# A change to a kernel

A Trainium2 kernel in raw Bass. Each change is traced through the code before it is run; then its result is given, and at the end why.

## The inputs

From the reference program:

~~~python
D_MODEL = 1024
BATCH = 1
SEQ = 256
DEPTH = 2
GRID_W = 64
A_HEADS = 4
A_DH = 64
B_HEADS = 8
B_DH = 64
NA_MAX_ROWS = 8
NA_COLS = 16
T5_BUCKETS = 32
T5_MAX_DIST = 128
Q_BLOCK = 128
C_HEADS = 4
C_DK = 128
C_DV = 256
C_GATE_RANK = 16
C_GATE_NORM = 16.0
C_CHUNK = 64
N_GROUPS = 4
EXP_PER_GROUP = 8
N_EXPERTS = N_GROUPS * EXP_PER_GROUP
TOP_K_IN_GROUP = 2
D_EXPERT = 512
EPS = 1e-6
MIX_WIDTH = A_HEADS * 2 * A_DH + B_HEADS * B_DH
EV_IN = 3 * A_HEADS * 2 * A_DH + 3 * B_HEADS * B_DH
OD_SIZES = (C_HEADS * C_DK, C_HEADS * C_DK, C_HEADS * C_DV, C_HEADS * C_DV, C_GATE_RANK, C_GATE_RANK)
OD_IN = sum(OD_SIZES)
N_EVEN = (DEPTH + 1) // 2
N_ODD = DEPTH // 2
kernel_name = "hybrid_diffattn_natten_gla_hmoe"
_drawn_inputs = setup_inputs
def setup_inputs(seed: int = 0) -> dict:
    key = jax.random.key(seed)
    ks = jax.random.split(key, 26)
    nrm = lambda k, shape, scale: jax.random.normal(k, shape, jnp.float32) * scale
    gain = lambda k, shape: 1.0 + nrm(k, shape, 0.02)
    return {
        'x': nrm(ks[0], (BATCH, SEQ, D_MODEL), 1.0),
        't5_bias': nrm(ks[1], (T5_BUCKETS, A_HEADS), 0.5),
        'norm_mix': gain(ks[2], (DEPTH, D_MODEL)),
        'norm_ffn': gain(ks[3], (DEPTH, D_MODEL)),
        'norm_final': gain(ks[4], (D_MODEL,)),
        'ev_w_in': nrm(ks[5], (N_EVEN, D_MODEL, EV_IN), D_MODEL ** -0.5),
        'ev_lambda': nrm(ks[6], (N_EVEN, 4, A_DH), 0.1),
        'ev_subln': gain(ks[7], (N_EVEN, 2 * A_DH)),
        'ev_rpb': nrm(ks[8], (N_EVEN, B_HEADS, 2 * NA_MAX_ROWS - 1, 2 * NA_COLS - 1), 0.5),
        'ev_w_out': nrm(ks[9], (N_EVEN, MIX_WIDTH, D_MODEL), MIX_WIDTH ** -0.5),
        'od_w_in': nrm(ks[10], (N_ODD, D_MODEL, OD_IN), D_MODEL ** -0.5),
        'od_w_gk_fwd': nrm(ks[11], (N_ODD, C_GATE_RANK, C_HEADS * C_DK), C_GATE_RANK ** -0.5),
        'od_b_gk_fwd': nrm(ks[12], (N_ODD, C_HEADS * C_DK), 0.1),
        'od_w_gk_bwd': nrm(ks[13], (N_ODD, C_GATE_RANK, C_HEADS * C_DK), C_GATE_RANK ** -0.5),
        'od_b_gk_bwd': nrm(ks[14], (N_ODD, C_HEADS * C_DK), 0.1),
        'od_out_norm': gain(ks[15], (N_ODD, C_DV)),
        'od_w_out': nrm(ks[16], (N_ODD, C_HEADS * C_DV, D_MODEL), (C_HEADS * C_DV) ** -0.5),
        'moe_w_grp': nrm(ks[17], (DEPTH, D_MODEL, N_GROUPS), D_MODEL ** -0.5),
        'moe_b_grp': nrm(ks[18], (DEPTH, N_GROUPS), 0.01),
        'moe_w_exp': nrm(ks[19], (DEPTH, D_MODEL, N_EXPERTS), D_MODEL ** -0.5),
        'moe_b_exp': nrm(ks[20], (DEPTH, N_EXPERTS), 0.01),
        'moe_w_gate': nrm(ks[21], (DEPTH, N_EXPERTS, D_MODEL, D_EXPERT), D_MODEL ** -0.5),
        'moe_w_up': nrm(ks[22], (DEPTH, N_EXPERTS, D_MODEL, D_EXPERT), D_MODEL ** -0.5),
        'moe_w_down': nrm(ks[23], (DEPTH, N_EXPERTS, D_EXPERT, D_MODEL), D_EXPERT ** -0.5),
    }
def setup_inputs(seed=0):
    import zlib
    import numpy as np
    out = dict(_drawn_inputs(seed))
    spreads = {}
    factors = {'norm_final': 2.869, 'od_b_gk_fwd': 2.71, 'od_out_norm': 3.193, 'moe_b_exp': 3.342}
    for name, (base, spread) in spreads.items():
        noise = np.random.default_rng([zlib.crc32(name.encode()), seed]).standard_normal(out[name].shape)
        drawn = base * np.exp(spread * noise) if base else spread * noise
        out[name] = __import__('jax').numpy.asarray(drawn.astype(out[name].dtype))
    for name, factor in factors.items():
        out[name] = (out[name] * factor).astype(out[name].dtype)
    return out
~~~

## The kernel

This version passes the check below. Parts that the changes do not touch are left out, as marked.

~~~python
from contextlib import ExitStack
import math
import concourse.bass as bass
import numpy as np
from concourse import mybir
OUTS = ["out"]
P = 128
F32 = mybir.dt.float32
I32 = mybir.dt.int32
ALU = mybir.AluOpType
ACT = mybir.ActivationFunctionType
AX_X = mybir.AxisListType.X
SEQ, D = 256, 1024
# ... lines 14 to 16 left out
HALF = 512
# ... lines 18 to 25 left out
C_HEADS, C_DK, C_DV, C_RANK, C_CHUNK = 4, 128, 256, 16, 64
# ... lines 27 to 31 left out
FT = D_EXPERT // P
QUARTER = D // 4
LAST_PARTS = ((0, 2), (2, 3), (3, 4))
KINDS = ("gate", "up", "down")
LIGHT, LIGHT_SLOTS = 3, 32
HEAVY, HEAVY_SLOTS = 2, 64
ROUND_SLOTS = LIGHT * LIGHT_SLOTS
# ... lines 39 to 54 left out
C_IDENT, C_TRIF, C_TRIB, C_RANKU, C_ONES, C_IOTA, C_CMASK, C_END = np.cumsum(
# ... lines 56 to 85 left out
def distance_rows(t5_bias):
    rel = np.arange(2 * SEQ) - (SEQ - 1)
    half, exact = T5_BUCKETS // 2, T5_BUCKETS // 4
# ... lines 89 to 93 left out
    at = P - 1 + np.arange(3 * P)[None, :] - np.arange(P)[:, None]
    return np.ascontiguousarray(np.asarray(t5_bias)[bucket[at]].transpose(0, 2, 1))
def window_bias(rpb):
# ... lines 97 to 100 left out
    for t in range(TILES):
        for rows, blocks in ((slice(0, EDGE_Q), (2 * t, 2 * t + 1)), (slice(EDGE_Q, P), (2, 1))):
            q = queries[t, rows][:, None]
            k = keys[list(blocks)].ravel()[None, :]
# ... lines 105 to 110 left out
def parameters(a):
    def blocks(g):
# ... lines 113 to 115 left out
    parts = [blocks(mix[0]), ffn[0].reshape(P, KT), blocks(mix[1]), ffn[1].reshape(P, KT), blocks(ffn[0]), blocks(ffn[1]),
             np.broadcast_to(bias, (P, 72)), np.asarray(a["od_out_norm"]).reshape(2, P).T, np.asarray(a["ev_subln"]).reshape(1, P).T]
    return np.ascontiguousarray(np.concatenate(parts, axis=1))
def by_unit(w, columns):
    units = []
    for c in range(IN_UNITS):
        u = w[:, c * HALF:(c + 1) * HALF].reshape(KT, P, 4, P)
        units.append(u.transpose((1, 2, 0, 3) if c in columns else (1, 0, 2, 3)).reshape(P, UNIT))
    return np.stack(units)
def out_units(w):
    return np.ascontiguousarray(w.reshape(2, 4, P, D).transpose(0, 2, 1, 3).reshape(2, P, UNIT))
def low_rank_columns(w):
    out = np.zeros((P, KT, 32 + C_RANK), np.float32)
    for m, at in enumerate((0, 32)):
        out[:, :, at:at + C_RANK] = w[:, 3 * D + m * C_RANK:3 * D + (m + 1) * C_RANK].reshape(KT, P, C_RANK).transpose(1, 0, 2)
    return out.reshape(P, KT * (32 + C_RANK))
def by_quarter(w):
    layers = w.shape[0]
    return np.ascontiguousarray(w.reshape(layers, EXPERTS, P, FT, 4, QUARTER).transpose(0, 1, 2, 4, 3, 5)
                                ).reshape(layers, EXPERTS, P, UNIT)
def build(nc, A, out):
    ctx = ExitStack()
    with ctx:
        def sb(name, shape, dt=F32):
            return ctx.enter_context(nc.sbuf_tensor("sb_" + name, shape, dt))
        def sem(name):
            return ctx.enter_context(nc.semaphore(name))
        ctx.enter_context(nc.allow_non_contiguous_dma(reason="small strided constants"))
        x = sb("x", [P, TILES, D])
# ... lines 145 to 151 stand in the diff
        places = sb("places", [P, TILES, 8], mybir.dt.uint32)
        psum = ctx.enter_context(nc.psum_tensor("psum", [P, 8, HALF], F32))
        unit = [weights[:, u * UNIT:(u + 1) * UNIT] for u in range(IN_UNITS + 3)]
# ... lines 155 to 159 left out
        def carve(n):
            used[0] += n
            assert used[0] <= ARENA, used[0]
            return arena[:, used[0] - n:used[0]]
        ident = cst[:, C_IDENT:C_IDENT + 128]
        tri = [cst[:, C_TRIF:C_TRIF + 128], cst[:, C_TRIB:C_TRIB + 128]]
        before = cst[:, C_RANKU:C_RANKU + 128]
        ones = cst[:, C_ONES:C_ONES + 1].to_broadcast([P, P])
        iota = cst[:, C_IOTA:C_IOTA + 64]
        cmask = cst[:, C_CMASK:C_CMASK + 256].rearrange("p (m i) -> p m i", m=2)
# ... lines 170 to 178 stand in the diff
        params = tiny(PARAMS)
        gain = params[:, 0:4 * KT].rearrange("p (n j) -> p n j", n=4)
        gain_r = params[:, 4 * KT:6 * KT].rearrange("p (l b) -> p l b", l=2)
# ... lines 182 to 184 left out
        lamc = tiny(4)
        warm, warm2, warm3 = tiny(1), tiny(1), tiny(1)
        oss1 = tiny(8)
        orr1 = tiny(8)
        oss = tiny(8)
        oms = tiny(16)
        wr = sb("wr", [P, 2, KT, 36])
        used[0] = 0
        qkT = carve(16 * SEQ).rearrange("p (b t) -> p b t", b=16)
        V0 = carve(TILES * D).rearrange("p (t n) -> p t n", t=TILES)
# ... lines 195 to 197 left out
        sc = carve(2 * HALF).rearrange("p (b n) -> p b n", b=2)
        pr = carve(2 * HALF).rearrange("p (b n) -> p b n", b=2)
        prT = carve(2 * SEQ).rearrange("p (b n) -> p b n", b=2)
        prTB = carve(B_PAIRS * HALF).rearrange("p (v n) -> p v n", v=B_PAIRS)
        dif = carve(2 * SEQ).rearrange("p (b n) -> p b n", b=2)
        mix = hn
        mixT = hT
# ... lines 205 to 210 left out
        Vmid = carve(HALF)
# ... lines 212 to 216 left out
        V1 = carve(TILES * D).rearrange("p (t n) -> p t n", t=TILES)
        sg1 = carve(TILES * D).rearrange("p (t n) -> p t n", t=TILES)
        lg = carve(4 * HALF).rearrange("p (c n) -> p c n", c=4)
        GATE_ROW = 32
# ... lines 221 to 286 left out
        sumsq_done = sem("sumsq_done")
# ... lines 288 to 292 left out
        hT_psum = sem("hT_psum")
        hT_done = sem("hT_done")
        x_half = sem("x_half")
# ... lines 296 to 304 left out
        out_psum = sem("out_psum")
# ... lines 306 to 350 left out
        w_ins = [A["ev_w_in_units"], A["od_w_in_units"]]
        w_outs = [A["ev_w_out_units"], A["od_w_out_units"]]
# ... lines 353 to 358 stand in the diff
            return hT[:, 4 * r:4 * r + 4, t * P:(t + 1) * P]
        PROJ_UNITS = 12
        PAIR_BANKS = (2, 3, 0, 1)
        def head_A(h, t):
            at = (2 * (h % 2) + t) * P
            return psum[:, 6 + h // 2, at:at + P]
        MAIN_COLS = (slice(0, EDGE), slice(GRID_W - EDGE, GRID_W))
        MID_COLS = (slice(EDGE, EDGE + MIDDLE), slice(EDGE + MIDDLE, EDGE + 2 * MIDDLE))
# ... lines 367 to 372 stand in the diff
        OUT_HEADS = (slice(0, 2), slice(2, 3), slice(3, 4))
        def head_values(v, i):
# ... lines 375 to 381 left out
        def _(sp):
            arena_free = ((o_psum, 8 + B_PAIRS), (o1T_done, 4))
            def mixer_weights(layer):
                for c in range(IN_UNITS):
                    if layer == 1:
                        sp.wait_ge(main.used[KINDS[c // 3]], ROUNDS)
                    at = 0
                    if layer == 0 and c == 0:
                        for b in range(2):
                            sp.dma_start(unit[c][:, at:at + D], w_ins[layer][c][:, at:at + D]
                                         ).then_inc(first_full[b], 16)
                            at += D
                    sp.dma_start(unit[c][:, at:UNIT], w_ins[layer][c][:, at:UNIT]).then_inc(in_full[c], 16)
# ... lines 395 to 407 left out
            def gate_weights():
                sp.dma_start(wgf.rearrange("p j c -> p (j c)"), A["od_low_rank"]).then_inc(gates_loaded, 16)
                for m, (w, b) in enumerate((("od_w_gk_fwd", "od_b_gk_fwd"), ("od_w_gk_bwd", "od_b_gk_bwd"))):
                    at = m * GATE_ROW
                    sp.dma_start(wgk[at:at + C_RANK, :], A[w][0]).then_inc(gates_loaded, 16)
                    sp.dma_start(wgk[at + C_RANK:at + C_RANK + 1, :], A[b]).then_inc(gates_loaded, 16)
# ... lines 414 to 422 left out
            def first_round(layer):
# ... lines 424 to 428 left out
                sp.wait_ge(*arena_free[layer])
                for k in range(LIGHT):
# ... lines 431 to 437 stand in the diff
                for part in range(4):
                    if part < 3:
# ... lines 440 to 442 left out
                    rows = slice(part * 2 * HALF, (part + 1) * 2 * HALF)
# ... lines 444 to 447 left out
                for half, (done_sem, count, full) in enumerate(((up_half_used, layer + 1, up_half_full),
                                                                (main.used["up"], layer * ROUNDS + 1, main.full["up"]))):
                    sp.wait_ge(done_sem, count)
                    rows = slice(half * 4 * HALF, (half + 1) * 4 * HALF)
# ... lines 452 to 457 left out
            def later_round(layer, s, n, r, columns=False):
# ... lines 459 to 463 left out
                for kind in KINDS:
                    sp.wait_ge(s.used[kind], n)
                    w = A["moe_w_" + kind][layer]
                    if columns and kind == "up":
                        for half in range(2):
                            at = slice(half * 4 * HALF, (half + 1) * 4 * HALF)
                            for k, e in enumerate(es):
                                src = w[bass.ds(e, 1)].rearrange("e (p j) n -> p (e j n)", p=P)
                                sp.dma_start(unit[SLOT[kind] + k][:, at], src[:, at]).then_inc(last_up[half], 16)
                        continue
                    if columns and kind == "down":
                        for i, (first, end) in enumerate(LAST_PARTS):
                            at = slice(first * FT * QUARTER, end * FT * QUARTER)
                            for k, e in enumerate(es):
                                src = w[bass.ds(e, 1)].rearrange("e p n -> p (e n)")
                                sp.dma_start(unit[SLOT[kind] + k][:, at], src[:, at]).then_inc(last_full[i], 16)
# ... lines 480 to 508 left out
            for t in range(TILES):
                for half in range(2):
                    cols = slice(half * HALF, (half + 1) * HALF)
                    sp.wait_ge(x_done, 2 * t + half + 1)
                    sp.dma_start(out[0, t * P:(t + 1) * P, cols], y[:, t, cols]).then_inc(out_stored, 16)
            sp.wait_ge(out_stored, 16 * TILES * 2)
        @block.gpsimd
        def _(gp):
# ... lines 517 to 523 left out
            for t in range(TILES):
                rows = slice(64 * (1 - t), 64 * (2 - t))
# ... lines 526 to 528 left out
                gp.tensor_copy(Vmid[rows], V0[rows, t, HALF:D]).then_inc(mid_done, 1)
        @block.scalar
        def _(act):
            act.dma_start(ident, A["ident"]).then_inc(ident_loaded, 16)
            act.dma_start(params, A["parameters"]).then_inc(params_loaded, 16)
            act.wait_ge(gp_done, 1)
            def square_sums(n):
                nc.scalar.activation(warm2, warm, ACT.Sqrt).then_inc(act_chain, 1)
                for k, (t, half) in enumerate(halves_in(n)):
                    if n == 0:
# ... lines 539 to 551 stand in the diff
                    for t in range(TILES):
                        square_roots(n, t)
            def square_roots(n, t):
                i = TILES * n + t
                act.wait_ge(ms_done, i + 1)
                nc.scalar.activation(rms[:, i:i + 1], rms[:, i:i + 1], ACT.Sqrt).then_inc(rms_done, 1)
            def scale_late(layer):
                i = TILES * (2 * layer + 1) + 1
                act.wait_ge(inv_late, layer + 1)
                nc.scalar.activation(hn[:, 1].rearrange("p (j c) -> p j c", j=KT), x[:, 1].rearrange("p (c j) -> p j c", j=KT),
                                     ACT.Copy, scale=rrms[:, i:i + 1]).then_inc(late_scaled, 1)
            def mixer0():
                act.wait_ge(hT_done, 4)
# ... lines 565 to 570 left out
                def probs(u):
# ... lines 572 to 574 left out
                    for m in range(2):
                        nc.scalar.activation(pr[:, u % 2, m * SEQ:(m + 1) * SEQ], sc[:, u % 2, m * SEQ:(m + 1) * SEQ],
                                             ACT.Exp, bias=negmax[:, 2 * u + m:2 * u + m + 1],
                                             accum_out=rowsum[:, 2 * u + m:2 * u + m + 1]).then_inc(pr_done, 1)
                def probs_B(v):
# ... lines 580 to 584 left out
                    for g in range(4):
                        at = 16 + 4 * v + g
                        nc.scalar.activation(pr[:, v % 2, g * P:(g + 1) * P], sc[:, v % 2, g * P:(g + 1) * P],
                                             ACT.Exp, bias=negmax[:, at:at + 1],
                                             accum_out=rowsum[:, at:at + 1]).then_inc(pr_done, 1)
                def turned(u):
# ... lines 591 to 622 left out
            def mixer1():
# ... lines 624 to 641 left out
                def squares(h):
                    act.wait_ge(o1_psum, h + 1)
                    for t in range(TILES):
                        nc.scalar.activation(o1[:, t, h * C_DV:(h + 1) * C_DV],
                                             psum[:, 6 + h % 2, t * C_DV:(t + 1) * C_DV], ACT.Square,
                                             accum_out=oss1[:, 4 * t + h:4 * t + h + 1]).then_inc(o1_ss, 1)
# ... lines 648 to 672 left out
            def expert_round(s, n, group=None, rows=ROUND_SLOTS, first=False):
# ... lines 674 to 680 left out
                nc.scalar.activation(ysel[0:rows, 0:HALF], psum[0:rows, 2], ACT.Copy).then_inc(s.y0_done, 1)
# ... lines 682 to 690 left out
            def final_rounds(s, k):
                expert_round(s, k * ROUNDS + HEAVY_ROUND + 1, group=k * MOE_GROUPS + EARLY_GROUPS + 1)
                expert_round(s, k * ROUNDS + LAST)
                if s is main:
                    act.wait_ge(third_psum, k + 1)
                    nc.scalar.activation(ysel[0:ROUND_SLOTS, 2 * QUARTER:3 * QUARTER], psum[0:ROUND_SLOTS, LAST_BANKS[1], 0:QUARTER],
# ... lines 697 to 714 left out
        def _(dve):
            def chained(ins, wait=True, count=[0]):
                count[0] += 1
                ins.then_inc(dve_chain, 1)
                if wait:
                    dve.wait_ge(dve_chain, count[0])
            def unchained(ins):
                chained(ins, False)
            def scale_x(n, t):
                i = TILES * n + t
                chained(nc.vector.tensor_scalar(hn[:, t].rearrange("p (j c) -> p j c", j=KT),
                                                x[:, t].rearrange("p (c j) -> p j c", j=KT), rrms[:, i:i + 1], None,
                                                ALU.mult))
            def inverse(n, t):
# ... lines 729 to 739 stand in the diff
                if n in (0, 2):
                    ins.then_inc(inv_done, 1)
                    dve.wait_ge(inv_done, n + t + 1)
# ... lines 743 to 747 left out
            def final_norm(t):
                i = TILES * 4 + t
                for half in range(2):
                    cols = slice(half * HALF, (half + 1) * HALF)
                    nc.vector.scalar_tensor_tensor(out=y[:, t, cols], in0=x[:, t, cols], scalar=rrms[:, i:i + 1],
                                                   in1=gfin[:, cols], op0=ALU.mult, op1=ALU.mult).then_inc(x_done, 1)
# ... lines 754 to 760 stand in the diff
                                            ALU.mult).then_inc(hT_done, 1)
                for t in range(TILES):
                    inverse(n, t)
# ... lines 764 to 766 left out
            def mixer0():
                def projected(i):
# ... lines 769 to 771 left out
                    if c in (2, 5):
                        by = rrms if c == 2 else rrmsB
                        nc.vector.tensor_scalar(V0[:, half, (c // 3) * HALF:(c // 3 + 1) * HALF], bank,
# ... lines 775 to 783 left out
                    elif c == 3:
                        raw = bank.rearrange("p (b r w) -> p b r w", b=2, r=ROWS)
                        inv = inv_row_q.rearrange("p (r w) -> p r w", r=ROWS)
                        for at, cols in QUERY_PARTS:
                            n = ROWS * (cols.stop - cols.start)
                            dst = qkT[:, 8 + 2 * half:10 + 2 * half, at:at + n].rearrange("p b (r w) -> p b r w", r=ROWS)
                            by = inv[:, :, cols].unsqueeze(1).to_broadcast([P, 2, ROWS, cols.stop - cols.start])
                            ins = nc.vector.tensor_tensor(dst, raw[:, :, :, cols], by, ALU.mult)
# ... lines 792 to 810 left out
                nc.vector.tensor_reduce(lamc[:, 0:2], prod, AX_X, ALU.add).then_inc(lam_sum, 1)
# ... lines 812 to 815 left out
                def scores(u):
# ... lines 817 to 822 left out
                    nc.vector.tensor_tensor(s, psum[:, 2:4, 0:SEQ], bias, ALU.add).then_inc(sc_read, 1)
# ... lines 824 to 826 left out
                def scores_B(v):
# ... lines 828 to 831 left out
                    nc.vector.tensor_tensor(sc[:, v % 2].rearrange("p (m k) -> p m k", m=2), psum[:, 2:4, 0:SEQ],
                                            biasB[:, v].rearrange("p (m k) -> p m k", m=2), ALU.add).then_inc(sc_read, 1)
# ... lines 834 to 836 left out
                def difference(u):
# ... lines 838 to 845 left out
                    nc.vector.scalar_tensor_tensor(out=d, in0=pr[:, u % 2, 0:SEQ], scalar=r[:, 0:1], in1=d,
                                                   op0=ALU.mult, op1=ALU.add).then_inc(att_done, 1)
# ... lines 848 to 881 left out
                nc.vector.tensor_scalar(oms[:, 0:8], oss, 1.0 / (2 * A_DH), EPS,
                                        ALU.mult, ALU.add).then_inc(oms_done, 1)
# ... lines 884 to 895 left out
                for r in range(2):
                    dve.wait_ge(mixT_psum, r + 1)
                    nc.vector.tensor_scalar(mixT[:, 2 * r:2 * r + 2, :].rearrange("p j t -> p (j t)"), psum[:, 2 + r], subln,
                                            None, ALU.mult).then_inc(mixT_done, 1)
# ... lines 900 to 911 stand in the diff
                add_half(1, 0)
                turned_half(0, 0)
# ... lines 914 to 922 stand in the diff
                nc.vector.memset(gT[GATE_ROW:GATE_ROW + C_RANK + 1], 1.0).then_inc(gT_ones, 1)
                dve.wait_ge(gT_ones, 2)
                take_inv_row(1)
                dve.wait_ge(gT_psum, 1)
                for m in range(2):
                    rows = slice(m * GATE_ROW, m * GATE_ROW + C_RANK)
                    nc.vector.tensor_tensor(gT[rows], psum[rows, 2, 0:SEQ], inv_row[1][rows], ALU.mult
                                            ).then_inc(gT_done, 1)
                def projected(i):
# ... lines 932 to 939 left out
                    else:
                        half, t = (i - 4) // 2, i % 2
                        nc.vector.tensor_scalar(V1[:, t, half * HALF:(half + 1) * HALF], bank,
# ... lines 943 to 956 left out
                for m, last in ((0, C_CHUNK - 1), (1, 0)):
                    src = ep[:, :, m, :].rearrange("p h (c i) -> p h c i", i=C_CHUNK)[:, :, :, last]
# ... lines 959 to 966 left out
                def masked(h):
# ... lines 968 to 976 left out
                    nc.vector.tensor_tensor(attm[:, h % 3].rearrange("p (t i) -> p t i", t=2), a4[:, :, 0],
                                            a4[:, :, 1], ALU.add).then_inc(att1_done, 1)
# ... lines 979 to 998 left out
                def gated(h):
# ... lines 1000 to 1002 left out
                    cols = slice(h * C_DV, (h + 1) * C_DV)
                    nc.vector.tensor_tensor(o1[:, :, cols], psum[:, 6 + h % 2].rearrange("p (t n) -> p t n", t=2),
                                            sg1[:, :, cols], ALU.mult).then_inc(o1_read, 1)
                def mean_squares(i):
                    dve.wait_ge(o1_ss, 2 * OUT_HEADS[i].stop)
                    nc.vector.tensor_scalar(head_values(orr1, i), head_values(oss1, i), 1.0 / C_DV, EPS,
                                            ALU.mult, ALU.add).then_inc(o1_ms, 1)
# ... lines 1010 to 1017 left out
                def turned(r):
# ... lines 1019 to 1043 left out
            def route(layer):
# ... lines 1045 to 1055 left out
                gmax, first = rt_s[:, :, 0:1], rt_s[:, :, 7:8]
# ... lines 1057 to 1074 left out
                V.tensor_tensor(rt_M, rt_pair[:, :, 0], rt_pair[:, :, 1], ALU.add).then_inc(mask_done, 1)
# ... lines 1076 to 1196 left out
            def second_half(s, n, rows=ROUND_SLOTS):
                dve.wait_ge(s.used["down"], n + (1 + s.started))
                nc.vector.tensor_copy(ysel[0:rows, HALF:D], psum[0:rows, 3]).then_inc(s.y1_done, 1)
            def add_round(s, n, quarters=range(4)):
                for i in quarters:
                    half, t = i // 2, i % 2
                    dve.wait_ge(s.scat_psum, n * 4 + (i + 1))
                    xs = x[:, t, half * HALF:(half + 1) * HALF]
                    nc.vector.tensor_tensor(xs, xs, psum[:, SCATTER_BANKS[i]], ALU.add).then_inc(s.x_added, 1)
            def add_last(q, scattered, before, banks, added):
                for t in range(TILES):
                    dve.wait_ge(scattered, before + (t + 1))
                    xs = x[:, t, q * QUARTER:(q + 1) * QUARTER]
                    nc.vector.tensor_tensor(xs, xs, psum[:, banks[t], 0:QUARTER], ALU.add).then_inc(added, 1)
# ... lines 1211 to 1227 left out
            def early_rounds(layer, s, ranks, k):
                def group(g, alone=False, before_heavy=False):
# ... lines 1230 to 1235 left out
                    else:
                        light_rounds(s, (ranks, g + 1), r, gn, following="light", alone=alone,
                                     first=layer if alone else None)
# ... lines 1239 to 1272 left out
            for layer in range(2):
# ... lines 1274 to 1279 left out
                with dve.If(extra > 0):
                    with dve.Fori(0, extra) as it:
                        rest = rt_new[:, 0:TILES]
                        for cols, slots in ((slice(0, LIGHT_EXPERTS), LIGHT_SLOTS),
                                            (slice(LIGHT_EXPERTS, EXPERTS), HEAVY_SLOTS)):
                            nc.vector.tensor_scalar(rest[:, :, cols], rest[:, :, cols], -float(slots), None, ALU.add
# ... lines 1286 to 1303 left out
        def _(pe):
            def mm(o, l, r, start, stop):
                return nc.tensor.matmul(o, l, r, start=start, stop=stop, skip_group_check=True)
            def turn_h(layer, halves):
                for t, r in halves:
# ... lines 1309 to 1313 left out
                    for jj in range(4):
                        ins = nc.tensor.transpose(psum[:, 2 * r + t, jj * P:(jj + 1) * P],
                                                  x[:, t, (4 * r + jj) * P:(4 * r + jj + 1) * P], ident)
                    ins.then_inc(hT_psum, 1)
            def spread_inverse(layer):
                for t in range(TILES):
                    i = 2 * TILES * layer + t
                    pe.wait_ge(inv_done, 2 * layer + t + 1)
# ... lines 1322 to 1340 stand in the diff
                    ins.then_inc(logit_psum, 1)
            def plain_tokens(j, i):
                return hT[:, j, i * P:(i + 1) * P]
# ... lines 1344 to 1347 left out
            def project(layer, c, i, group, step, by_token, free=None):
# ... lines 1349 to 1354 left out
                if by_token:
                    w = unit[c].rearrange("p (j n) -> p j n", j=KT)
                    for j in range(4 * step, 4 * step + 4):
                        ins = mm(psum[:, group % 2], by_token(j, i), w[:, j, :], j == 0, j == KT - 1)
                else:
                    w = unit[c].rearrange("p (b j n) -> p b j n", b=4, j=KT)
                    for j in range(KT):
                        ins = mm(psum[:, group % 2, step * SEQ:(step + 1) * SEQ], w[:, 2 * i + step, j], hT[:, j, :],
                                 j == 0, j == KT - 1)
                if step == 1:
                    ins.then_inc(proj_psum, 1)
# ... lines 1366 to 1388 stand in the diff
                    c = g // 2
                    project(0, c, g % 2, g, step, {2: plain_tokens, 5: column_tokens}.get(c),
                            (proj0_done, g - 1) if g >= 2 else None)
                def scores(u):
# ... lines 1393 to 1397 left out
                    for m in range(2):
                        rows = slice(64 * m, 64 * m + 64)
                        ins = mm(psum[:, 2 + m, 0:SEQ], qkT[rows, b, t * P:(t + 1) * P], qkT[rows, b + 4, :],
                                 True, True)
                    ins.then_inc(sc_psum, 1)
                def scores_B(v):
# ... lines 1404 to 1408 left out
                    for t in range(TILES):
                        for m in range(2):
                            rows = slice(64 * m, 64 * m + 64)
                            mm(psum[0:EDGE_Q, 2 + m, t * P:(t + 1) * P], q[rows, t * P:t * P + EDGE_Q],
                               k[rows, t:t + 3:2, :], True, True)
                        for m in range(2):
                            rows = slice(64 * m, 64 * m + 64)
                            ins = mm(psum[EDGE_Q:P, 2 + m, t * P:(t + 1) * P], q[rows, t * P + EDGE_Q:(t + 1) * P],
                                     k[rows, 1:3, :], True, True)
                    ins.then_inc(sc_psum, 1)
                def turn(u):
# ... lines 1420 to 1423 left out
                    for i in range(2 if u < 8 else 4):
                        ins = nc.tensor.transpose(psum[:, 4 + u % 2, i * P:(i + 1) * P], src[:, i * P:(i + 1) * P],
                                                  ident)
# ... lines 1427 to 1484 left out
            def mixer1():
# ... lines 1486 to 1494 left out
                def gates(c):
                    t, m = c // 2, c % 2
                    rows = slice(m * GATE_ROW, m * GATE_ROW + C_RANK + 1)
                    mm(psum[:, 2 + c], gT[rows, t * P:(t + 1) * P], wgk[rows, :], True, True).then_inc(lx_psum, 1)
# ... lines 1499 to 1553 left out
                for h in range(C_HEADS):
                    for m in range(2):
                        for t in range(TILES):
                            ins = mm(psum[:, 4 + h, m * SEQ + t * P:m * SEQ + (t + 1) * P],
# ... lines 1558 to 1577 left out
                def turn_o1(r):
                    pe.wait_ge(o1_done, max(r, 1))
                    for i in range(4):
                        b, t = 2 * r + i // 2, i % 2
                        ins = nc.tensor.transpose(psum[:, r, i * P:(i + 1) * P], o1[:, t, b * P:(b + 1) * P], ident)
                    ins.then_inc(o1T_psum, 1)
                for r in range(C_HEADS - 1):
                    turn_o1(r)
                project_out(1, range(8), {2 * r: (o1T_done, r + 1) for r in range(C_HEADS)},
                            6, lambda: turn_o1(C_HEADS - 1))
# ... lines 1588 to 1595 stand in the diff
                mm(psum[:, 3, 0:64], before, rt_M.rearrange("p t e -> p (t e)"), True, False)
                mm(psum[:, 3, 32:64], ones, rt_M[:, 0, :], False, True).then_inc(rank_psum, 1)
                mm(psum[:, 2, 64:96], ones, rt_M[:, 0, :], True, False)
                mm(psum[:, 2, 64:96], ones, rt_M[:, 1, :], False, True).then_inc(rank_psum, 1)
            def gather(s, gn, after, slots=GROUP_SLOTS):
                pe.wait_ge(s.sel_done, gn * 2 + 1)
                for b in range(4):
# ... lines 1603 to 1606 left out
                    for jj in range(2):
                        j = 2 * b + jj
                        for t in range(TILES):
                            ins = mm(psum[:, GATHER_BANKS[b], jj * slots:(jj + 1) * slots],
                                     hn[:, t, j * P:(j + 1) * P], sel[:, t, 0:slots], t == 0, t == TILES - 1)
                    ins.then_inc(s.gath_psum, 1)
            def gather_round(s, gn, after, h, k=None):
# ... lines 1614 to 1617 left out
                for b in range(2):
# ... lines 1619 to 1623 left out
                    for jj in range(4):
                        j = 4 * b + jj
                        for t in range(TILES):
                            ins = mm(psum[:, bank, jj * ROUND_SLOTS:(jj + 1) * ROUND_SLOTS],
                                     hn[:, t, j * P:(j + 1) * P], sel[:, t, h * ROUND_SLOTS:(h + 1) * ROUND_SLOTS],
# ... lines 1629 to 1637 left out
            def scatter(s, n, h, half, rows=ROUND_SLOTS):
                pe.wait_ge((s.y0_done, s.y1_done)[half], n + 1)
                for t in range(TILES):
                    i = 2 * half + t
                    pe.wait_ge(s.x_added, n * 4 + (i + 3))
                    mm(psum[:, SCATTER_BANKS[i]], gselT[0:rows, h, t * P:(t + 1) * P],
                       ysel[0:rows, half * HALF:(half + 1) * HALF], True, True).then_inc(s.scat_psum, 1)
            def last_columns(s, k, n, h, us):
                def multiply(i, done_sem):
                    first, end = LAST_PARTS[i]
                    pe.wait_ge(last_full[i], 16 * LIGHT * (k + 1))
                    ws = [down_columns(u, first, end - first) for u in us]
                    for f in range(FT):
                        for e in range(LIGHT):
                            at = f * ROUND_SLOTS + e * LIGHT_SLOTS
# ... lines 1653 to 1656 left out
                def scatter_quarter(q, banks, t, done_sem):
                    mm(psum[:, banks[t], 0:QUARTER], gselT[0:ROUND_SLOTS, h, t * P:(t + 1) * P],
                       ysel[0:ROUND_SLOTS, q * QUARTER:(q + 1) * QUARTER], True, True).then_inc(done_sem, 1)
# ... lines 1660 to 1672 left out
            def expert_round(s, k, r, gn, h, heavy=False, holds=False, first=False, frees=False, prior=True, turn=False, ahead=None,
# ... lines 1674 to 1686 left out
                def expand(kind, bank):
# ... lines 1688 to 1696 left out
                    for j in range(KT):
# ... lines 1698 to 1705 left out
                        for e in range(experts):
                            at = h * rows + e * slots
# ... lines 1708 to 1740 left out
                else:
                    for half in range(2):
                        ws = [down_columns(u, 2 * half, 2) for u in us]
                        for f in range(FT):
                            for e in range(experts):
                                at = f * rows + e * slots
                                ins = mm(psum[slots * e:slots * (e + 1), 2 + half].rearrange("p (q n) -> p q n", q=2),
                                         hidT[:, at:at + slots], ws[e][:, f], f == 0, f == FT - 1)
# ... lines 1749 to 1751 left out
                if first:
# ... lines 1753 to 1755 left out
            def early_rounds(s, k, held_gate=False):
                def group(g, first=False, last=False):
                    gn = k * MOE_GROUPS + g
                    expert_round(s, k, g * 2, gn, 0, first=first, frees=first and held_gate, prior=not first, turn=True)
                    expert_round(s, k, g * 2 + 1, gn, 1, ahead=P if last else GROUP_SLOTS, holds=first and held_gate)
                gather_round(s, k * MOE_GROUPS, k * ROUNDS, 0, k)
                group(0, first=True)
                with pe.Fori(1, EARLY_GROUPS - 1) as g:
                    group(g)
                group(EARLY_GROUPS - 1, last=True)
# ... lines 1766 to 1776 left out
            for kind in KINDS:
                pe.sem_inc(more.used[kind], 1)
            pe.wait_ge(ident_loaded, 16)
# ... lines 1780 to 1786 stand in the diff
                early_rounds(main, layer, held_gate=True)
                pe.wait_ge(routed, layer + 1)
                extra, past = further(pe, layer)
# ... lines 1790 to 1799 left out
def kernel(**inputs):
# ... lines 1801 to 1817 left out
    arrays["ident"] = _np.ascontiguousarray(constants[:, :P])
    arrays["cst"] = _np.ascontiguousarray(constants[:, P:])
    A = {n: nc.dram_tensor(n, a.shape, F32, kind="ExternalInput").ap() for n, a in arrays.items()}
    out = nc.dram_tensor("out", (1, SEQ, D), F32, kind="ExternalOutput").ap()
# ... lines 1822 to 1824 left out
~~~

## The check

Each version is built for the chip and then run in the instruction-level simulator with its race detector on. The run must end, and the outputs must be finite and agree with the reference within bounds. A version can fail by a data race, a semaphore race, a deadlock, NaN or inf, wrong values, a read of memory that it has not written, or a refusal by the build. The simulator fills memory that was never written with NaN and refuses most reads of bytes that still belong to an earlier tile. The race detector takes semaphore waits and drains, with what follows from them, as order. Queue order serves between TensorE's matmuls and transposes, except in the row-tile case below; on another engine it does not order a compute instruction's write after an earlier compute instruction's read, whatever the distance. It also counts as data races, when nothing orders them, two engines on one PSUM bank and 32-partition quadrant, reads included; two matmuls from different row tiles of one tiling mode into one bank and quadrant; and two Pool instructions in which different Q7 cores both read or both write the same 16 partitions, the cores being counted from each operand's start partition. A wait on an engine's compute instruction covers its earlier compute instructions. Most reads of SBUF or PSUM bytes last written under another tensor's name are refused, padding included.

## Change 1, to the kernel above

~~~diff
--- before.py
+++ after.py
@@ -145,7 +145,7 @@
         hn = sb("hn", [P, TILES, D])
         hT = sb("hT", [P, KT, SEQ])
         cst = sb("cst", [P, C_END])
-        small = sb("small", [P, 256])
+        small = sb("small", [P, 264])
         weights = sb("weights", [P, IN_UNITS * UNIT + ARENA])
         passes = sb("passes", [P, 2], I32)
         order = sb("order", [P, EXPERTS], I32)
@@ -170,9 +170,10 @@
         sused = [0]
         def tiny(n):
             sused[0] += n
-            assert sused[0] <= 256, sused[0]
+            assert sused[0] <= 264, sused[0]
             return small[:, sused[0] - n:sused[0]]
         sumsq = tiny(20)
+        sumsq_last = tiny(2)
         ms_part = tiny(10)
         rms = tiny(10)
         rrms = tiny(10)
@@ -353,6 +354,8 @@
         TURN_ORDER = [[(0, 0), (0, 1), (1, 0), (1, 1)], [(0, 0), (1, 0), (0, 1), (1, 1)]]
         def halves_in(n):
             return TURN_ORDER[0] if n % 2 else TURN_ORDER[min(n, 1)]
+        def stages(n):
+            return 4 * n + n // 2
         def x_blocks(t, r):
             if (t, r) == (1, 0):
                 return hid.rearrange("p (j t) -> p j t", j=4)
@@ -367,6 +370,8 @@
         QUERY_PARTS = ((0, MAIN_COLS[0]), (EDGE_Q, MID_COLS[0]), (P, MAIN_COLS[1]), (P + EDGE_Q, MID_COLS[1]))
         def down_columns(u, q, n):
             return u.rearrange("p (q f n) -> p f q n", q=4, f=FT)[:, :, q:q + n]
+        QUARTER_OUT_BANKS = (7, 5)
+        QUARTER_TURN_BANKS = (1, 4)
         LAST_BANKS = (2, 3, 4)
         THIRD_BANKS = (5, 6)
         FOURTH_BANKS = (7, 4)
@@ -431,7 +436,7 @@
                     known(layer, "down", k, unit[SLOT["down"] + k], main.full["down"])
                 known(layer, "gate", LIGHT, held, held_full)
                 known(layer, "down", LIGHT, held_down, held_down_full)
-                sp.wait_ge(out_psum, 4 * layer + 4)
+                sp.wait_ge(out_psum, 5 * layer + 5)
                 for k in range(2):
                     known(layer, "gate", k, unit[SLOT["gate"] + k], main.full["gate"])
             def second_round(layer):
@@ -539,13 +544,21 @@
                         if half == 0:
                             act.wait_ge(x_loaded[t], 16)
                     elif n % 2:
-                        act.wait_ge(x_half, 4 * (n // 2) + (k + 1))
+                        act.wait_ge(x_half, 5 * (n // 2) + (k + 1))
                     else:
                         act.wait_ge(main.x_added, 4 * ROUNDS * (n // 2) + (k + 1))
+                    at = 4 * n + 2 * t + half
+                    total = sumsq[:, at:at + 1]
                     cols = slice(half * HALF, (half + 1) * HALF)
-                    at = 4 * n + 2 * t + half
-                    nc.scalar.activation(hn[:, t, cols], x[:, t, cols], ACT.Square, accum_out=sumsq[:, at:at + 1]
+                    if n % 2 and k == 3:
+                        cols = slice(2 * QUARTER, 3 * QUARTER)
+                    nc.scalar.activation(hn[:, t, cols], x[:, t, cols], ACT.Square, accum_out=total
                                          ).then_inc(sumsq_done, 1)
+                    if n % 2 and k == 3:
+                        cols = slice(3 * QUARTER, D)
+                        act.wait_ge(x_half, 5 * (n // 2) + 5)
+                        nc.scalar.activation(hn[:, t, cols], x[:, t, cols], ACT.Square,
+                                             accum_out=sumsq_last[:, n // 2:n // 2 + 1]).then_inc(sumsq_done, 1)
                     if n % 2 and half:
                         square_roots(n, t)
                 if n % 2 == 0:
@@ -729,11 +742,17 @@
                 i = TILES * n + t
                 first = 4 * n + 2 * t
                 at = [halves_in(n).index((t, half)) for half in range(2)]
-                dve.wait_ge(sumsq_done, 4 * n + at[0] + 1)
+                dve.wait_ge(sumsq_done, stages(n) + at[0] + 1)
                 chained(nc.vector.tensor_scalar(ms_part[:, i:i + 1], sumsq[:, first:first + 1], 1.0 / D, EPS,
                                                 ALU.mult, ALU.add))
-                dve.wait_ge(sumsq_done, 4 * n + at[1] + 1)
-                nc.vector.scalar_tensor_tensor(out=rms[:, i:i + 1], in0=sumsq[:, first + 1:first + 2], scalar=1.0 / D,
+                dve.wait_ge(sumsq_done, stages(n) + at[1] + 1)
+                last = sumsq[:, first + 1:first + 2]
+                if n % 2 and t:
+                    chained(nc.vector.scalar_tensor_tensor(out=ms_part[:, i:i + 1], in0=last, scalar=1.0 / D,
+                                                           in1=ms_part[:, i:i + 1], op0=ALU.mult, op1=ALU.add))
+                    last = sumsq_last[:, n // 2:n // 2 + 1]
+                    dve.wait_ge(sumsq_done, stages(n) + 5)
+                nc.vector.scalar_tensor_tensor(out=rms[:, i:i + 1], in0=last, scalar=1.0 / D,
                                                in1=ms_part[:, i:i + 1], op0=ALU.mult, op1=ALU.add).then_inc(ms_done, 1)
                 dve.wait_ge(rms_done, i + 1)
                 ins = nc.vector.reciprocal(rrms[:, i:i + 1], rms[:, i:i + 1])
@@ -754,7 +773,7 @@
             def gains(layer):
                 n = 2 * layer
                 for k, (t, r) in enumerate(halves_in(n)):
-                    dve.wait_ge(hT_psum, 4 * n + k + 1)
+                    dve.wait_ge(hT_psum, stages(n) + k + 1)
                     nc.vector.tensor_tensor(hT[:, 4 * r:4 * r + 4, t * P:(t + 1) * P],
                                             psum[:, 2 * r + t].rearrange("p (j t) -> p j t", j=4),
                                             gain[:, n, 4 * r:4 * r + 4].unsqueeze(2).to_broadcast([P, 4, P]),
@@ -900,12 +919,21 @@
             def residual(layer):
                 n = 2 * layer + 1
                 def add_half(t, half):
-                    dve.wait_ge(out_psum, 4 * layer + 2 * t + half + 1)
+                    dve.wait_ge(out_psum, 5 * layer + 2 * t + half + 1)
                     xs = x[:, t, half * HALF:(half + 1) * HALF]
                     nc.vector.tensor_tensor(xs, xs, psum[:, 4 + 2 * t + half], ALU.add).then_inc(x_half, 1)
+                def add_quarter(q):
+                    dve.wait_ge(out_psum, 5 * layer + 4 + q)
+                    xs = x[:, 1, (2 + q) * QUARTER:(3 + q) * QUARTER]
+                    nc.vector.tensor_tensor(xs, xs, psum[:, QUARTER_OUT_BANKS[q], 0:QUARTER], ALU.add).then_inc(x_half, 1)
                 def turned_half(t, r):
-                    dve.wait_ge(hT_psum, 4 * n + 2 * t + r + 1)
+                    dve.wait_ge(hT_psum, stages(n) + 2 * t + r + 1)
                     nc.vector.tensor_copy(x_blocks(t, r), psum[:, r].rearrange("p (j t) -> p j t", j=4)
+                                          ).then_inc(hT_done, 1)
+                def turned_quarter(q):
+                    dve.wait_ge(hT_psum, stages(n) + 4 + q)
+                    nc.vector.tensor_copy(x_blocks(1, 1)[:, 2 * q:2 * q + 2, :],
+                                          psum[:, QUARTER_TURN_BANKS[q], 0:QUARTER].rearrange("p (j t) -> p j t", j=2)
                                           ).then_inc(hT_done, 1)
                 add_half(0, 0)
                 add_half(0, 1)
@@ -914,9 +942,11 @@
                 turned_half(0, 1)
                 inverse(n, 0)
                 scale_x(n, 0)
+                add_quarter(0)
                 turned_half(1, 0)
-                add_half(1, 1)
-                turned_half(1, 1)
+                turned_quarter(0)
+                add_quarter(1)
+                turned_quarter(1)
                 inverse(n, 1)
             def mixer1():
                 nc.vector.memset(gT[0:C_RANK + 1], 1.0).then_inc(gT_ones, 1)
@@ -1322,19 +1352,29 @@
                     ins = mm(psum[:, 6, t * P:(t + 1) * P], rrms[:, i:i + 1].to_broadcast([P, P]), ident, True, True)
                 ins.then_inc(inv_psum, 1)
             def turn_x(layer, t, r):
-                pe.wait_ge(x_half, 4 * layer + 2 * t + r + 1)
+                pe.wait_ge(x_half, 5 * layer + 2 * t + r + 1)
                 if t:
-                    pe.wait_ge(hT_done, 8 * layer + 4 + r + 1)
+                    pe.wait_ge(hT_done, stages(2 * layer + 1) + r + 1)
                 for b in range(4 * r, 4 * r + 4):
                     ins = nc.tensor.transpose(psum[:, r, (b % 4) * P:(b % 4 + 1) * P], x[:, t, b * P:(b + 1) * P],
+                                              ident)
+                ins.then_inc(hT_psum, 1)
+            def turn_quarter(layer, q):
+                pe.wait_ge(x_half, 5 * layer + 4 + q)
+                if q == 0:
+                    pe.wait_ge(hT_done, stages(2 * layer + 1) + 2)
+                for i in range(2):
+                    b = 4 + 2 * q + i
+                    ins = nc.tensor.transpose(psum[:, QUARTER_TURN_BANKS[q], i * P:(i + 1) * P], x[:, 1, b * P:(b + 1) * P],
                                               ident)
                 ins.then_inc(hT_psum, 1)
             def keep_warm(times):
                 for _ in range(times):
                     mm(psum[:, 0], ident, cst[:, 0:HALF], True, True)
             def logits(layer, t, r):
-                pe.wait_ge(hT_done, 8 * layer + 4 + 2 * t + r + 1)
                 for b in range(4 * r, 4 * r + 4):
+                    if b == 4 * r or (t and b == 6):
+                        pe.wait_ge(hT_done, stages(2 * layer + 1) + 2 * t + r + 1 + (b == 6))
                     ins = mm(psum[:, 2 + t, 0:36], x_blocks(t, r)[:, b % 4, :], wr[:, layer, b, :],
                              b == 0, b == KT - 1)
                 if r:
@@ -1366,23 +1406,30 @@
             def project_out(layer, blocks, turned, hook_at, hook):
                 pe.wait_ge(out_full, 32 * (layer + 1))
                 w = [unit[h].rearrange("p (b n) -> p b n", b=4) for h in range(2)]
-                for i in range(4):
+                for i in range(3):
                     t, half = i // 2, i % 2
                     for at, b in enumerate(blocks):
                         if i == 0 and at == hook_at:
                             hook()
-                        if i == 3 and at == 0:
-                            turn_x(layer, 0, 0)
-                            turn_x(layer, 0, 1)
-                        if i == 3 and at == 4:
+                        if i == 0 and at in turned:
+                            pe.wait_ge(*turned[at])
+                        ins = mm(psum[:, 4 + i], mixT[:, b, t * P:(t + 1) * P],
+                                 w[b // 4][:, b % 4, half * HALF:(half + 1) * HALF], at == 0, at == 7)
+                    ins.then_inc(out_psum, 1)
+                for q in range(2):
+                    if q == 0:
+                        turn_x(layer, 0, 0)
+                        turn_x(layer, 0, 1)
+                    for at, b in enumerate(blocks):
+                        if q and at == 0:
                             turn_x(layer, 1, 0)
                             pe.wait_ge(wr_scaled, 2)
                             logits(layer, 0, 0)
                             logits(layer, 0, 1)
-                        if i == 0 and at in turned:
-                            pe.wait_ge(*turned[at])
-                        ins = mm(psum[:, 4 + i], mixT[:, b, t * P:(t + 1) * P],
-                                 w[b // 4][:, b % 4, half * HALF:(half + 1) * HALF], at == 0, at == 7)
+                        if q and at == 4:
+                            turn_quarter(layer, 0)
+                        ins = mm(psum[:, QUARTER_OUT_BANKS[q], 0:QUARTER], mixT[:, b, P:2 * P],
+                                 w[b // 4][:, b % 4, (2 + q) * QUARTER:(3 + q) * QUARTER], at == 0, at == 7)
                     ins.then_inc(out_psum, 1)
             def mixer0():
                 def project0(g, step):
@@ -1588,8 +1635,8 @@
             def route(layer):
                 if layer == 0:
                     pe.wait_ge(cst_loaded, 2 * 16)
-                turn_x(layer, 1, 1)
                 logits(layer, 1, 0)
+                turn_quarter(layer, 1)
                 logits(layer, 1, 1)
                 keep_warm(3)
                 pe.wait_ge(mask_done, layer + 1)
@@ -1780,7 +1827,7 @@
             for layer in range(2):
                 if layer == 0:
                     turn_h(0, halves_in(0))
-                pe.wait_ge(hT_done, 4 * (2 * layer) + 4)
+                pe.wait_ge(hT_done, stages(2 * layer) + 4)
                 (mixer0, mixer1)[layer]()
                 route(layer)
                 pe.wait_ge(late_scaled, layer + 1)
~~~

### Trace

1. Hunks in order.
- `small` grows from 256 to 264 floats, and `sumsq_last = tiny(2)` is new.
- `stages(n) = 4n + n//2` is new, with `QUARTER_OUT_BANKS = (7, 5)` and `QUARTER_TURN_BANKS = (1, 4)`.
- SP waits for `out_psum` at `5 * layer + 5`.
- ACT `square_sums`: the last half of an odd n is split into columns 512:768 and 768:1024, with five `sumsq_done` increments.
- DVE `inverse` adds the third partial sum.
- `gains` and `turned_half` use `stages`.
- DVE gains `add_quarter` and `turned_quarter`, in a new order.
- PE `turn_x`, new `turn_quarter`, `logits`: counts on `x_half`, `hT_done` and `hT_psum`.
- PE `project_out`: three halves into banks 4, 5, 6, then two quarters into banks 7 and 5.
- PE `route`: `turn_quarter(layer, 1)` sits between the two `logits` calls. The layer loop waits at `stages(2 * layer) + 4`.

2. Space and first writes. `tiny` takes 2 more floats, so usage is at most 258 of 264. The tensor grows by 32 bytes per partition; the SBUF total cannot be formed here. `sumsq_last` is written by an ACT `accum_out` before DVE waits for `stages(n) + 5`, which closes that read.

3. Counts. `stages` gives 0, 4, 9, 13, 18 for n = 0 to 4. Even norms produce 4 increments and odd norms 5, so the starting values are 0, 4, 9, 13, 18. `x_half` and `out_psum` reach 5 per layer: three halves and two quarters. SP's 5 and 10 match. Left-out waits on these semaphores cannot be checked.

4. ACT with n = 1: k = 0, 1, 2 wait for `x_half` 1, 2, 3. At k = 3 the wait is 4, and `add_quarter(0)` has then finished columns 512:768. The second piece waits for 5, covering 768:1024. The ranges agree with `x[:, 1, (2 + q) * QUARTER:(3 + q) * QUARTER]`.

5. `inverse(1, 1)`: `at` is [2, 3], so the waits are 7, 8 and 9. The in-place update of `ms_part` is followed by `chained`'s wait on `dve_chain`, and the previous write was also chained. The final read of `ms_part` is ordered. All operands are SBUF fp32, and the arithmetic sums three pieces plus EPS once.

6. PSUM reuse, layer 0. Bank 5 receives half i = 1 and is read by `add_half(0, 1)`, which makes `x_half` 2. The second quarter writes bank 5 after `turn_x(0, 0, 1)` waited for `x_half` 2 and `turn_x(0, 1, 0)` waited for 3. Closed. Bank 7 has no earlier reader inside `project_out`; earlier mixer uses sit partly in left-out lines.

7. Bank 1 is written by `turn_x(.., 0, 1)` and read by `turned_half(0, 1)`, giving `hT_done` base + 2. `turn_quarter(.., 0)` waits for exactly base + 2. Bank 4 was read by `add_half(0, 0)`, `x_half` base + 1, and `turn_quarter(.., 1)` waits for `x_half` base + 5. Neither bank conflicts.

8. Does the accumulation in bank 5 survive the transposes at `at == 4`? The group started at `at == 0` in bank 5, while the transposes go to bank 1 and `logits` to bank 2. The Trainium skill's PSUM page says a first matmul clears written-bits only in its own 2 KiB bank. The partial sum is safe.

9. Deadlock check. DVE runs add(0,0), add(0,1), add(1,0), turned(0,0), turned(0,1), inverse, scale, add_quarter(0), turned(1,0), turned_quarter(0), add_quarter(1), turned_quarter(1). PE needs `x_half` base + 4 in mid-quarter 1, and DVE supplies it after `out_psum` base + 4, raised by quarter 0. `add_quarter(1)` needs `out_psum` base + 5, raised after the remaining matmuls, which need nothing more. No cycle.

10. `logits`: (1, 0) waits for base + 3. (1, 1) waits for base + 4 at b = 4 and base + 5 at b = 6. These match `turned_half(1, 0)`, `turned_quarter(0)` and `turned_quarter(1)`.

11. Where does `turned_quarter(0)` write? `x_blocks(1, 1)` falls through to `return hT[:, 4 * r:4 * r + 4, t * P:(t + 1) * P]`, so the destination is `hT[:, 4:6, 128:256]`. The kernel has `mixT = hT`. Are those bytes still being read?

12. Quarter 1 in `project_out` reads `mixT[:, b, P:2 * P]`, the token-tile 1 columns, for every b in `blocks`. Layer 1 calls `project_out(1, range(8), ...)`. At `at == 0..3` it reads b = 0..3. At `at == 4`, `turn_quarter(layer, 0)` is issued and its last transpose raises `hT_psum` to 13 + 4 = 17. Only afterwards do the matmuls read `mixT[:, 4, 128:256]` and `mixT[:, 5, 128:256]`.

13. DVE's `turned_quarter(0)` waits only for `hT_psum` at `stages(3) + 4` = 17, then copies transposed x into `hT[:, 4:6, 128:256]`. That wait covers PE work up to the transposes, but not the b = 4 and b = 5 matmuls behind them. No other wait helps: `out_psum` 10 is awaited later, in `add_quarter(1)`. PE reads and the DVE write of the same SBUF bytes are therefore unordered.

14. Does the other mid-quarter copy share this? `turned_half(1, 0)` writes `hid`, not `hT`, so it does not touch `mixT`. `turned_half(0, r)` writes columns 0:128, last read by halves i = 0 and 1; PE had completed those before the transposes. `turned_quarter(1)` follows `add_quarter(1)`'s wait for all quarter matmuls. Before the change, the (1, 1) transpose was issued in `route`, behind every `mixT` read. Only `turned_quarter(0)` is exposed.

15. Layer 0's block order is left out, so whether it has the same overlap is undecided. Layer 1's order is printed and suffices.

16. Ranking: the unordered write at `hT[:, 4:6, 128:256]` against the layer 1 output projection exists on every schedule. Wrong values could follow from it, since weights for b = 4 or 5 may load transposed x, but the race detector should report the pair first. The forecast is a data race in SBUF.

Verdict before the run: it fails with a data race (chance of passing: 5 in 100).

### Result

The version failed with a data race.

~~~text
RaceCondition: Single-core race (core 0)
WRITE(sb_hT) without proper synchronization with prior op READ(sb_hT) which is PE instruction #1726, but this WRITE is only synchronized with PE instructions through #1725.
Prior Instruction I-8568 :  PE Matmult out=[dt.float32@psum_set+2560:[[4096, 128], [1, 256]]] in=[dt.float32@sb_weights_set+4864:[[49152, 128], [1, 256]], dt.float32@sb_hT_set+1152:[[2048, 128], [1, 128]]] start_tensor_calc=False stop_tensor_calc=False tile_size=(128, 128) tile_position=(0, 0) 
Current Instruction I-4462 : DVE TensorCopy wait:S[hT_psum]>=17 out=[dt.float32@sb_hT_set+1152:[[2048, 128], [256, 2], [1, 128]]] in=[dt.float32@psum_set+512:[[4096, 128], [1, 256]]]  update:S[hT_done]++1
~~~

## Trying a fix

Step 13 found it: the `TensorCopy` waiting for `hT_psum` 17 is `turned_quarter(0)`, and its order ends at PE #1725, one short of Matmult #1726, which reads `sb_hT_set+1152`. Calling `add_quarter(1)` first supplies the missing wait, `out_psum` 10, and keeps both quarters and their transposes.

~~~diff
--- before.py
+++ after.py
@@ -945,6 +945,6 @@
                 add_quarter(0)
                 turned_half(1, 0)
+                add_quarter(1)
                 turned_quarter(0)
-                add_quarter(1)
                 turned_quarter(1)
                 inverse(n, 1)
~~~

`add_quarter(1)` waits for `out_psum` at `5 * layer + 5`, so every `mixT` read precedes both quarter copies, in layer 0 too. `x_half` and `hT_done` keep their totals and each keeps its own order. No cycle arises: the second quarter's matmuls need only `turned_half(0, 1)`, `x_half` base + 4 and earlier signals. The remaining risk is a second fault in left-out waits or later bank uses, hidden by this stop. Chance of passing: 87 in 100.

The patched version passed the check.

The run confirms that the order of the two DVE calls was the fault, with the counts and banks still consistent; the patched version was not run on a chip. The patch cures the race and keeps both quarters and their early transposes. It gives up the overlap of the first quarter's copy with the last output matmuls, and also waits for blocks 6 and 7, which that copy does not touch.

## Why change 1 failed

The deciding rule is the check's: a semaphore wait covers the signalling PE instruction and those before it, none after. In the kernel before the change, `turn_x(layer, 1, 1)` stood in `route`, behind every `mixT` read, so its signal covered them all.

A chip is exposed too: the Trainium skill's architecture page calls unsynchronised access by two engines to the same memory a real hazard. Whether values go wrong there is not run.

The trace in hindsight. The forecast of a data race in SBUF was right, and steps 11 to 13 decided it. Step 15 rests on a left-out line, the layer 0 block order. The result names only layer 1, while the patched version waits for all output matmuls in both layers. Its pass supports steps 5 to 10 on the split sum, the bank reuse and the counts; the absence of a cycle in step 9 is borne out for the new DVE order. It also supports step 6 on bank 7, whose earlier uses are partly unprinted. The wrong values in step 16 were not observed, since the run stopped at the race.

To carry over. When a transpose and its copy-out are moved into the middle of a matmul group, check whether the copy's destination aliases an operand that matmuls queued after the signalling transpose still read, block by block in the printed loop order.
